# A change to a kernel

A Trainium2 kernel in raw Bass. Each change is traced through the code before it is run; then its result is given, and at the end why.

## The inputs

From the reference program:

~~~python
D_MODEL = 1024
BATCH = 1
SEQ = 256
DEPTH = 2
FOX_HEADS = 8
FOX_HEAD_DIM = 64
MLA_HEADS = 8
MLA_Q_RANK = 256
MLA_KV_RANK = 128
MLA_NOPE_DIM = 64
MLA_ROPE_DIM = 32
MLA_V_DIM = 64
ROPE_THETA = 10000.0
DN_HEADS = 8
DN_HEAD_DIM = 64
DN_CONV_WIDTH = 4
DN_CHUNK = 64
D_FF = 2816
Q_BLOCK = 128
N_BRANCH = 3
NORM_EPS = 1e-6
FOX_WIDTH = FOX_HEADS * FOX_HEAD_DIM
MLA_QK_DIM = MLA_NOPE_DIM + MLA_ROPE_DIM
MLA_WIDTH = MLA_HEADS * MLA_V_DIM
DN_WIDTH = DN_HEADS * DN_HEAD_DIM
IN_WIDTHS = (FOX_WIDTH, FOX_WIDTH, FOX_WIDTH, FOX_HEADS,
             MLA_Q_RANK, MLA_KV_RANK, MLA_ROPE_DIM,
             DN_WIDTH, DN_WIDTH, DN_WIDTH, DN_WIDTH, DN_HEADS, DN_HEADS,
             N_BRANCH * D_MODEL)
N_IN = sum(IN_WIDTHS)
CTX_LEN = 256
GRID_W = 64
HEAD_DIM = 64
AXIS_DIM = HEAD_DIM // 2
ATTN_WIDTH = D_MODEL // 2
N_Q_HEADS = ATTN_WIDTH // HEAD_DIM
N_KV_HEADS = N_Q_HEADS // 4
KV_WIDTH = N_KV_HEADS * HEAD_DIM
FOURIER_WIDTH = D_MODEL // 4
FOURIER_GROUP = 64
def setup_inputs(seed=0):
    out = dict(first_inputs(seed))
    for name, value in second_inputs(seed + 1).items():
        if name != "x":
            out[name + "_2"] = value
    return out
def setup_inputs(seed=0):
    import zlib
    import numpy as np
    out = dict(_drawn_inputs(seed))
    spreads = {}
    factors = {'mla_q_norm': 3.885,
     'ctx_2': 3.888,
     'norm1_g_2': 8.0,
     'norm2_g_2': 4.58,
     'q_norm_g_2': 8.0,
     'k_norm_g_2': 8.0,
     'gmlp_v_g_2': 8.0,
     'b_spatial_2': 8.0}
    for name, (base, spread) in spreads.items():
        noise = np.random.default_rng([zlib.crc32(name.encode()), seed]).standard_normal(out[name].shape)
        drawn = base * np.exp(spread * noise) if base else spread * noise
        out[name] = jnp.asarray(drawn.astype(out[name].dtype))
    for name, factor in factors.items():
        out[name] = (out[name] * factor).astype(out[name].dtype)
    return out
~~~

## The kernel

This version passes the check below. Parts that the changes do not touch are left out, as marked.

~~~python
from contextlib import ExitStack
import numpy as np
import concourse.bass as bass
from concourse import mybir
F32 = mybir.dt.float32
BF16 = mybir.dt.bfloat16
I32 = mybir.dt.int32
ALU = mybir.AluOpType
ACT = mybir.ActivationFunctionType
AX_X = mybir.AxisListType.X
EXP_LN = "natural_log_exp_and_others"
P = 128
T = 256
TT = T // P
D = 1024
KD = D // P
DEPTH = 2
# ... lines 18 to 25 left out
CHUNK = 64
# ... lines 27 to 42 left out
TWO_UP, TWO_DOWN = 8, 8
# ... lines 44 to 64 left out
    seen, unit, out = {}, 0, {}
    for n, (name, width, units) in enumerate(groups):
        i = seen.get(name, 0)
        seen[name] = i + 1
# ... lines 69 to 76 left out
MUS = {"one": 2 * FFN_MU, "ctx": TWO_MU, "twoa": TWO_MU, "two": TWO_MU}
# ... lines 78 to 81 left out
    return sum(PIECES.get(g[0], 1) for g in groups[s::SLOTS])
def loads_before(groups, n):
    return sum(PIECES.get(g[0], 1) for g in groups[n % SLOTS:n + 1:SLOTS])
def stream_places(parts):
    out, seen, at = {}, {}, 0
    for name, width in parts:
        i = seen.get(name, 0)
        seen[name] = i + 1
# ... lines 90 to 162 left out
    at, out, uses = 0, {}, [0, 0, 0]
# ... lines 164 to 181 left out
NV = 102
# ... lines 183 to 195 left out
    def __init__(self, handle, counts, first=0):
        counts.setdefault("twoa", counts.get("two", 0))
        self.handle, self.counts, self.start, at = handle, counts, {}, first
        for sec, (turns, _) in SECTIONS.items():
            self.start[sec] = at
            at += turns * counts.get(sec, 0)
    def at(self, c, k):
        return self.handle, self.counts.get(c.sec, 0) * c.turn + (self.start[c.sec] + k)
class Place:
    def __init__(self, sec, turn=0):
        self.sec, self.turn = sec, turn
def build(nc, stream, x_in, ctx_in, cond, positions, vec1, vec2, bada, consts, tables, out):
    with ExitStack() as ctx:
        def sb(name, shape, dt=F32):
            return ctx.enter_context(nc.sbuf_tensor(name, shape, dt))
        def sem(name):
            return ctx.enter_context(nc.semaphore(name))
        def signal(name, first=0, **counts):
            return Signal(sem(name), counts, first)
        slot = [sb(f"weights{s}", [P, FULL]) for s in range(SLOTS)]
        xT = sb("residual", [P, KD, T])
        act = sb("normed", [P, KD, T])
        hT = sb("hidden", [P, KF2, T])
        sq = sb("squares", [P, KD, T])
        part = sb("square_sums", [P, T])
        rstd = sb("rstd", [P, T])
        sg = sb("silu_gate", [P, 2, T])
        vec = sb("vectors", [P, NV])
# ... lines 224 to 273 left out
        h_turned = {"one": qkv[:, 10:12, :], "two": qkv[:, 8:12, :].rearrange("p (t a) j -> p t (a j)", t=TT)}
# ... lines 275 to 303 left out
        spot = ctx.enter_context(nc.psum_tensor("spots", [P, 6, 512], F32))
# ... lines 305 to 308 left out
        w_bank, v_bank = spot[:, 4, 0:T], spot[:, 5, 0:T]
# ... lines 310 to 317 left out
        p1_done, p2_done, p4_done, p5_done, p6_done, p7_done = (signal(f"product{i}_done", **MUS) for i in (1, 2, 4, 5, 6, 7))
        p3_done = signal("product3_done", SLOTS, **MUS)
        sums_made = signal("weight_sums_made", **{k: 4 * n for k, n in MUS.items()})
        c1_kept, u2_kept, u4_kept = (signal(f"{n}_kept", **MUS) for n in ("c1", "u2", "u4"))
        c11_made, c21_made = (signal(f"{n}_made", 1, **MUS) for n in ("c11", "c21"))
        c22_made = signal("c22_made", **MUS)
        x_taken = signal("chain_bank_taken", 2, **MUS)
        x_diffs = signal("input_differences_made", one=8, ctx=4, two=4)
        hidden_made = signal("hidden_made", one=2 * FFN_UP, ctx=TWO_UP, two=TWO_UP)
        low_made = signal("low_tiles_made", one=2, ctx=1, two=1)
        squares = signal("squares_made", one=3, ctx=1, twoa=2, two=1)
# ... lines 329 to 334 stand in the diff
        final_squares, final_sums, final_rstd = sem("final_squares_made"), sem("final_squares_summed"), sem("final_rstd_made")
        keys_loaded = sem("second_key_weights_loaded")
        kv_scaled, kv_normed = sem("second_key_input_scaled"), sem("second_key_input_normed")
        normed = signal("tile_normed", one=3 * KD, ctx=2 * KD, two=2 * KD)
# ... lines 339 to 344 stand in the diff
        lat_made = signal("latents_normed", one=1)
        rows_abs = signal("rows_abs_made", one=1)
        rows_exp = signal("rows_exp_made", one=1)
# ... lines 348 to 361 left out
        qk_scaled = signal("qk_normed", ctx=1, twoa=2, two=1)
# ... lines 363 to 384 left out
        def unit(c, name, i, part=0):
# ... lines 386 to 400 left out
        def main(c):
            return c.sec in ("twoa", "two")
        def key_unit(c, part):
            return unit(c, "out", 1, 2)[0] if part else unit(c, "fg", 0, 2)[0]
        def pieces(c):
# ... lines 406 to 411 stand in the diff
            return (Place("one", c.turn - 1), 2) if c.turn else (Place("load"), 0)
        def ada_units(c, which):
            return ADA_AT if which else ADA_FIRST
        def last_layer(c):
            return c.sec == "one" and c.turn == DEPTH - 1
        def mu_half(c, k):
            return 4 if (c.sec != "one" or k < FFN_UP) else DOWN_HALF[(k - FFN_UP) % 3]
        def mu_up(c):
            return FFN_UP if c.sec == "one" else TWO_UP
# ... lines 421 to 427 left out
        def by_tokens(c, k):
            return k < mu_up(c)
# ... lines 430 to 437 left out
        def mu_bank(c, which, k):
            return lin[:, (k + 1 + which) % 2 if c.sec == "one" else k % 2, 0:T]
# ... lines 440 to 443 left out
        def _(sp):
            sp.dma_start(xT[:, 0:4, :], x_in[:, 0:4, :]).then_inc(x_here[0], 16)
            sp.sem_inc(p3_done.handle, SLOTS)
            sp.sem_inc(x_taken.handle, 2)
            for signal_ in (*lin_taken, *spot_taken, spot_ready, c11_made, c21_made):
                sp.sem_inc(signal_.handle, 1)
            base = 0
            for sec, (turns, groups) in SECTIONS.items():
# ... lines 452 to 457 left out
                def before(c, n):
# ... lines 459 to 465 left out
                def load_keys():
                    sp.wait_ge(*p3_done.at(Place("ctx"), TWO_UP + 7))
# ... lines 468 to 516 left out
                else:
                    for l in range(turns):
                        for n in range(len(groups)):
                            load(n, l * size + base, before(Place(sec, l), n))
                            if (sec, l, n) == ("one", 0, 1):
                                load_small()
                base += turns * size
            c = Place("two")
            sp.wait_ge(*x_taken.at(c, TWO_UP + 4))
# ... lines 526 to 528 left out
            sp.wait_ge(*x_taken.at(c, TWO_MU))
# ... lines 530 to 532 left out
        def _(pool):
            def keep(c, l):
                pool.wait_ge(*spot_use(c, ("kdup", 0)))
                pool.tensor_copy(k_ctx[:, l], keys[:, :, T:]).then_inc(kept.handle, 1)
                pool.wait_ge(*taken(c, unit(c, "kuv", 0, 1)[0]))
                pool.tensor_copy(v_ctx[:, l], vals[:, TT:, :]).then_inc(kept.handle, 1)
# ... lines 539 to 549 stand in the diff
            pool.dma_start(tbl[:, 0:NB], tables).then_inc(tables_here, 16)
            pool.wait_ge(*normed.at(Place("ctx"), 1))
            pool.dma_start(vec_k, vec2[1]).then_inc(vec_b_here.handle, 16)
            keep(Place("ctx"), 0)
# ... lines 554 to 565 stand in the diff
                n = GROUP[c.sec][name, i][0]
                pe.wait_ge(*loaded[n % SLOTS].at(c, (turns + loads_before(SECTIONS[c.sec][1], n)) * 16))
                return slot[n % SLOTS]
            def free_unit(c, u, before=0):
                pe.wait_ge(*lin_taken[u % 2].at(c, before + u // 2))
# ... lines 571 to 583 left out
            def sum_begun(c):
                banks = free_spot(c, ("sum", 1))
                pe.wait_ge(*res_sums.at(c, 2))
                pe.matmul(banks[:, 0, 0:T], ones[:, :], part[:, :], start=True, stop=False, skip_group_check=True)
            def square_sums(c, i):
                banks = free_spot(c, ("sum", i))
                if (c.sec, i) == ("ctx", 2):
                    pe.wait_ge(final_sums, 1)
                    pe.matmul(banks[:, 0, 0:T], ones[:, :], act[:, 0, :], start=True, stop=False)
# ... lines 593 to 604 stand in the diff
                    late = (6, 7, 4, 5)
                if c.sec == "one" or i != 1:
                    mm = pe.matmul(banks[:, 0, 0:T], ones[:, :], ctx_part if context else part[:, :], start=True, stop=not late,
                                   skip_group_check=True)
                for n, kt in enumerate(late):
                    if c.sec == "load":
                        pe.wait_ge(*res_squares.at(c, 2))
                    elif c.sec == "cload":
# ... lines 613 to 622 stand in the diff
            def ada_sums(c, i):
                banks = free_spot(c, ("ada", i))
                pe.wait_ge(cond_made, 1)
# ... lines 626 to 632 left out
            def multiply(c, which):
                count, up = MUS[c.sec] // len(MU_GROUP[c.sec]), mu_up(c)
                base = count * which
                norms = 2 * KD * which if c.sec == "one" else KD
                before = (which or c.sec != "one")
                pe.wait_ge(*lin_taken[0].at(c, halves[c.sec] if before else 0))
                if not (c.sec == "one" and which):
                    pe.wait_ge(*lin_taken[1].at(c, halves[c.sec] if before else 0))
                pe.wait_ge(*spot_taken[2].at(c, SPOT_USES[c.sec][2] if before else 0))
                def quarter(dst, weights, n, moving, first, rows_=False):
                    if rows_:
                        for kt in range(n):
                            mm = pe.matmul(dst.rearrange("p (m c) -> p m c", m=2), moving(kt), weights[:, :, kt, :], start=(first and kt == 0),
                                           stop=(kt == n - 1), skip_group_check=True)
                        return mm
                    for m in range(2):
                        for kt in range(n):
                            mm = pe.matmul(dst[:, m * P:m * P + P], weights[:, m, kt, :], moving(kt),
                                           start=(first and m == 0 and kt == 0), stop=(kt == n - 1), skip_group_check=True)
                    return mm
                def normed_tile(k, kt, tile):
                    if k == 0:
                        whole = kt >= 4 and c.sec == "one" and c.turn and not which
                        pe.wait_ge(*normed.at(c, norms + (KD if whole else kt + 1)))
                    return tile
                def raw(k):
                    n_group = MU_GROUP[c.sec][which] + k
                    opening = (c.sec, c.turn, n_group) == ("one", 0, 0)
                    if opening:
# ... lines 662 to 665 left out
                    moving = mu_moving(c, which, k)
                    if k >= up:
                        units = DOWN_HALF if c.sec == "one" else (2,) * 4
                        chunk = (k - up) % len(units)
                        pe.wait_ge(*hidden_made.at(c, up * which + sum(units[:chunk + 1])))
                    pe.wait_ge(*x_taken.at(c, base + k - 1))
                    if k == 1 and c.sec == "one" and which:
                        pe.wait_ge(*lin_taken[1].at(c, halves[c.sec]))
                    quarter(mu_bank(c, which, k), a11, n, lambda kt: normed_tile(k, kt, moving(kt)[0][:, 0:P]), True, by_tokens(c, k)
                            ).then_inc(p1_done.handle, 1)
                    if opening:
                        pe.wait_ge(piece_here[1], 16)
# ... lines 678 to 698 stand in the diff
                def end(k):
# ... lines 700 to 705 stand in the diff
                    pe.wait_ge(*sums_made.at(c, 4 * (base + k) + 4))
                    quarter(mu_bank(c, which, k), a12, n, lambda kt: moving(kt)[1][:, P:T], False, by_tokens(c, k)
                            ).then_inc(p3_done.handle, 1)
                raw(0)
                for k in range(count):
# ... lines 711 to 713 left out
                    if (c.sec, k) == ("ctx", FINAL_SUM):
                        square_sums(c, 2)
                    if k + 1 < count:
                        raw(k + 1)
                    elif c.sec in ("ctx", "twoa"):
                        sum_begun(c)
                    end(k)
                if c.sec == "twoa" or (which and last_layer(c)):
                    pe.wait_ge(*c21_made.at(c, base + count))
                    square_sums(c, 2 if c.sec == "one" else 1)
                    if c.sec == "one":
                        square_sums(Place("cload"), 0)
            def plain(c, name, i, part):
# ... lines 727 to 730 left out
                if name == "lat":
                    pe.wait_ge(*x_taken.at(c, FFN_MU - 1 + part))
                    for m in range(2):
                        for n, kt in enumerate((0, 1, 2, 3, 6, 7, 4, 5)):
                            if (part, m) == (0, 0):
                                pe.wait_ge(*normed.at(c, KD + n + 1))
# ... lines 737 to 743 stand in the diff
                    for kt in range(KD):
                        mm = pe.matmul(dst, act[:, kt, part * P:part * P + P], w[:, kt * 512:kt * 512 + 512],
                                       start=(kt == 0), stop=(kt == KD - 1))
# ... lines 747 to 756 left out
            def dense_part(c, name, i, part, first, end):
# ... lines 758 to 760 left out
                for quarter in range(first, end):
                    m, k0 = quarter // 2, 4 * (quarter % 2)
# ... lines 763 to 823 left out
            def turn(c, i):
# ... lines 825 to 1199 left out
            def two(c, order):
                for step, i in order:
# ... lines 1202 to 1208 left out
                    elif step == "csum":
                        pe.wait_ge(*c21_made.at(Place("ctx"), TWO_MU))
# ... lines 1211 to 1231 left out
        def _(act_e):
            e_ = act_e
            def activate(dst, src, func, **kw):
                return nc.scalar.activation(dst, src, func, **kw)
            def wait_spot(c, step, i=0):
                n, banks, s = spot_of(c, step, i)
                e_.wait_ge(*spot_ready.at(c, n + 1))
                return banks, spot_taken[s].handle
            def wait_unit(c, u, before=0):
                e_.wait_ge(*lin_ready.at(c, before + u + 1))
# ... lines 1242 to 1246 left out
            def square_piece(c, k):
                e_.drain()
                e_.wait_ge(*taken(c, pieces(c)[k]))
                activate(sq[:, 2 * k:2 * k + 2, :], residual(c)[0][:, 2 * k:2 * k + 2, :], ACT.Square
                         ).then_inc(res_squares.handle, 1)
            def res_root(c, i, here=False):
                if not here:
                    e_.preload_act_table_set(EXP_LN)
                banks, free = wait_spot(c, ("sum", i))
                root(ctx_rstd if last_layer(c) and i == 2 else residual(c)[1][:, :], banks[:, 0, 0:T], 1.0 / D, free).then_inc(res_rstd.handle, 1)
            def two_halves(tile):
                return tile.rearrange("p (m t) -> p m t", m=2)
            def keep_raw(c, which, base, k):
                e_.wait_ge(*p1_done.at(c, base + k + 1))
                activate(c1s[k % 2], mu_bank(c, which, k), ACT.Copy).then_inc(c1_kept.handle, 1)
            def load_ada(c, i):
# ... lines 1263 to 1266 left out
                elif c.turn:
                    last_ada = SPOT["one"]["ada", 2 * ADAS - 1][0][0]
                    e_.wait_ge(*spot_ready.at(Place("one", c.turn - 1), last_ada + 1))
                places_, size = STREAM["one"]
                e_.dma_start(vqv[:, :], stream[bass.ds(c.turn * size + places_["ada", i], P * FULL)].rearrange(
                    "(p w) -> p w", p=P)).then_inc(ada_loaded.handle, 16)
            def multiply(c, which):
                count, up = MUS[c.sec] // len(MU_GROUP[c.sec]), mu_up(c)
                base = count * which
                downs = len(DOWN_HALF) if c.sec == "one" else 4
                first = c.sec == "one"
                def keep_c1(k):
                    keep_raw(c, which, base, k)
                def gate_half(k, t, src):
                    activate(sg[:, t, :], src, ACT.Silu, scale=token_rstd[:, t:t + 1]).then_inc(gate_made.handle, 1)
                def move_blocks(k):
                    e_.wait_ge(*h_made.at(c, up * which + k + 1))
# ... lines 1284 to 1290 stand in the diff
                e_.drain()
                if c.sec == "twoa":
                    shifts(c, 1, range(4))
# ... lines 1294 to 1299 left out
                if c.sec == "one" and not which:
                    res_root(*input_sum(c, which))
                    if c.turn == 0:
                        e_.wait_ge(cond_here, 16)
                        activate(cond_s, cond_s, ACT.Silu).then_inc(cond_made, 1)
                for k in range(count):
                    e_.wait_ge(*p6_done.at(c, base + k + 1))
                    activate(u2s[k % 2], mu_bank(c, which, k), ACT.Copy).then_inc(u2_kept.handle, 1)
                    if (c.sec, k) == ("ctx", NEXT_NORM + 1):
                        shifts(Place("twoa"), 0, range(4))
                    if by_tokens(c, k) and first:
                        if k:
                            e_.wait_ge(*h_made.at(c, up * which + k))
                        else:
                            e_.wait_ge(*token_rstds.at(c, which + 1))
                        e_.wait_ge(*c11_made.at(c, base + k + 1))
                        gate_half(k, 0, c11)
                    e_.wait_ge(*p5_done.at(c, base + k + 1))
                    activate(u4s[k % 2], mu_bank(c, which, k), ACT.Copy).then_inc(u4_kept.handle, 1)
# ... lines 1319 to 1336 left out
                    if (c.sec, k) == ("ctx", FINAL_SUM):
                        e_.preload_act_table_set(EXP_LN)
                        banks, free = wait_spot(c, ("sum", 2))
                        root(rstd[:, :], banks[:, 0, 0:T], 1.0 / D, free).then_inc(final_rstd, 1)
                    if (c.sec, k) == ("ctx", NEXT_NORM + 1):
                        shifts(Place("twoa"), 0, range(4, KD))
                    if last_layer(c) and which and k == CONTEXT_AT:
# ... lines 1344 to 1346 left out
                    if k < up:
                        if c.sec == "one":
                            e_.wait_ge(*p3_done.at(c, base + k + 1))
                            gate_half(k, 1, mu_bank(c, which, k))
# ... lines 1351 to 1357 stand in the diff
                        e_.wait_ge(*x_taken.at(c, base + up + downs))
                        activate(sq[:, 0:4, :], residual(c)[0][:, 0:4, :], ACT.Square).then_inc(res_squares.handle, 1)
                if c.sec == "two":
                    return
                if last_layer(c) and which:
                    e_.preload_act_table_set(EXP_LN)
                e_.wait_ge(*low_made.at(c, which + 1))
                activate(sq[:, 6:8, :], residual(c)[0][:, 6:8, :], ACT.Square).then_inc(res_squares.handle, 1)
                e_.wait_ge(*x_taken.at(c, base + count))
                activate(sq[:, 4:6, :], residual(c)[0][:, 4:6, :], ACT.Square).then_inc(res_squares.handle, 1)
                if c.sec == "twoa" or (c.sec == "one" and (not which or last_layer(c))):
                    res_root(c, (2 * which) if c.sec == "one" else 1, last_layer(c) and which)
# ... lines 1370 to 1401 left out
            def lat_squares(c):
# ... lines 1403 to 1405 left out
                activate(sq[:, 0:3, :], lat[:, 0:3, :], ACT.Square).then_inc(squares.handle, 1)
            def latnorm(c):
                banks, free = wait_spot(c, ("latnorm", 0))
                activate(sg[:, 0, :], banks[:, 0, 0:T], ACT.Ln, scale=1.0 / 256, bias=EPS)
                activate(sg[:, 1, :], banks[:, 0, T:2 * T], ACT.Ln, scale=1.0 / P, bias=EPS).then_inc(free, 1)
                e_.drain()
                activate(sg[:, :, :], sg[:, :, :], ACT.Exp, scale=-0.5).then_inc(rstds.handle, 1)
            def rows(c):
                e_.wait_ge(*vec_here.at(c, 16))
# ... lines 1415 to 1424 left out
            def scores(c, i):
                banks, free = wait_spot(c, ("scores", i))
                e_.wait_ge(*max_made.at(c, i + 1))
                if i >= 2:
                    e_.wait_ge(*spot_ready.at(c, SPOT[c.sec]["turn", i - 2][0][0] + 1))
                for e in range(2):
                    for t, cols_ in enumerate((slice(0, P), slice(P, P + T))):
                        ins = activate(prob[:, i % 2, e, cols_], banks[:, e, cols_], ACT.Exp,
                                       bias=mx[:, i % 2, t, e:e + 1], accum_out=rs[:, i % 2, t, e:e + 1])
                ins.then_inc(free, 1)
            def turn(c, i):
# ... lines 1436 to 1471 left out
            def gate(c, i):
# ... lines 1473 to 1478 left out
                for m in range(2):
                    col = V_BGATE + 2 * i + m
                    ins = activate(gt[:, i % 2, m, :], src[:, m * T:m * T + T], ACT.Sigmoid, bias=vec[:, col:col + 1])
# ... lines 1482 to 1551 left out
            def scores_two(c, i):
# ... lines 1553 to 1557 left out
                for e in range(2):
                    ins = activate(prob2[:, i % 2, e, 0:n], banks[:, e, 0:n], ACT.Exp,
# ... lines 1560 to 1630 left out
        def _(ve):
            def wait_spot(c, step, i=0):
                n, banks, s = spot_of(c, step, i)
                ve.wait_ge(*spot_ready.at(c, n + 1))
                return banks, spot_taken[s].handle
# ... lines 1636 to 1648 left out
            def add_squares(c, i, k):
                for kt in range(max(2 * k, 1), 2 * k + 2):
# ... lines 1651 to 1653 left out
                    ins = ve.tensor_tensor(part[:, :], sq[:, 0, :] if kt == 1 else part[:, :], sq[:, kt, :], ALU.add)
# ... lines 1655 to 1661 left out
            def ada_bias(c, i):
# ... lines 1663 to 1667 left out
                turned = ada_s[:, i % 2, 0:P].rearrange("p (m j) -> p m j", m=4)[:, :, 0:2]
# ... lines 1669 to 1687 left out
            def folded_angles():
# ... lines 1689 to 1695 left out
                ve.tensor_scalar(angle[:, 1, :], angle[:, 1, :], -1.0, QUARTER_TURN, ALU.mult, ALU.add).then_inc(turn_here, 1)
# ... lines 1697 to 1707 left out
            def early_sums(c, which, k):
                n_group = MU_GROUP[c.sec][which] + k
                a11, _, a21, a22 = mu_quarters(c, which, k)
                ve.wait_ge(*loaded[n_group % SLOTS].at(c, loads_before(SECTIONS[c.sec][1], n_group) * 16))
                ve.tensor_tensor(mu_sum(c, k), a21, a22, ALU.add).then_inc(sums_made.handle, 1)
                ve.tensor_tensor(a21, a11, a21, ALU.subtract).then_inc(sums_made.handle, 1)
            def multiply(c, which):
                count, up = MUS[c.sec] // len(MU_GROUP[c.sec]), mu_up(c)
                base = count * which
# ... lines 1717 to 1720 left out
                def sum_two(k):
                    a11 = mu_quarters(c, which, k)[0]
                    ve.drain()
                    ve.wait_ge(*p1_done.at(c, base + k + 1))
                    ve.tensor_tensor(a11, mu_sum(c, k), a11, ALU.subtract).then_inc(sums_made.handle, 1)
                def sum_four(k):
                    a11, a12, _, _ = mu_quarters(c, which, k)
                    ve.drain()
                    ve.wait_ge(*p2_done.at(c, base + k + 1))
                    ve.tensor_tensor(a12, a12, a11, ALU.subtract).then_inc(sums_made.handle, 1)
                def add_to(tiles, tok, src, m0):
                    if first:
                        return ve.scalar_tensor_tensor(res[:, m0:m0 + tiles, tok], src, 0.5, res[:, m0:m0 + tiles, tok],
                                                       ALU.mult, ALU.add)
                    for m in range(tiles):
                        ins = ve.scalar_tensor_tensor(res[:, m0 + m, tok], src[:, m, :], cur_of[c.sec][:, 40 + m0 + m:41 + m0 + m],
                                                      res[:, m0 + m, tok], ALU.mult, ALU.add)
                    return ins
# ... lines 1739 to 1744 stand in the diff
                    ve.wait_ge(*vec_here.at(c, 16))
                    ve.wait_ge(x_here[0], 16)
                    gained(act, V_FFN1, range(4))
# ... lines 1748 to 1759 left out
                else:
                    norm_two(c, 1, range(7))
                    ve.wait_ge(*normed.at(c, KD + 4))
                    first_difference()
                    norm_two(c, 1, range(7, KD))
# ... lines 1765 to 1779 stand in the diff
                    ve.tensor_tensor(h1[:, d, :], a[:, :, tok1], a[:, :, tok0], ALU.subtract)
                    ve.tensor_tensor(a[:, :, tok1], b[:, :, tok1], a[:, :, tok1], ALU.subtract)
                    ve.drain()
                    ve.tensor_tensor(h2[:, d, :], b[:, :, tok1], h1[:, d, :], ALU.subtract)
                    ve.drain()
                    ve.tensor_tensor(h4[:, d, :], b[:, :, tok0], h2[:, d, :], ALU.subtract).then_inc(hidden_made.handle, 1)
                def token_factors():
# ... lines 1787 to 1791 left out
                    ve.tensor_reduce(token_rstd, diagonal, AX_X, ALU.add).then_inc(token_rstds.handle, 1)
                for k in range(count):
                    x_bank = mu_bank(c, which, k)
                    m0 = 4 * ((k - up) // downs)
                    ve.wait_ge(*p2_done.at(c, base + k + 1))
                    ve.wait_ge(*c1_kept.at(c, base + k + 1))
                    ve.tensor_tensor(c11, w_bank, c1s[k % 2], ALU.add).then_inc(c11_made.handle, 1)
# ... lines 1799 to 1805 left out
                    ve.wait_ge(*u4_kept.at(c, base + k + 1))
                    ve.wait_ge(*p7_done.at(c, base + k + 1))
                    ve.tensor_tensor(c2_tok[:, 1, :] if k < up else c2[:, :, tok1], v_bank if k < up else halves_of(v_bank),
                                     u4s[k % 2] if k < up else halves_of(u4s[k % 2]), ALU.add).then_inc(c22_made.handle, 1)
# ... lines 1810 to 1815 left out
                    ve.wait_ge(*u2_kept.at(c, base + k + 1))
                    ve.wait_ge(*p4_done.at(c, base + k + 1))
                    ve.tensor_tensor(c2_tok[:, 0, :] if k < up else c2[:, :, tok0], v_bank if k < up else halves_of(v_bank),
                                     u2s[k % 2] if k < up else halves_of(u2s[k % 2]), ALU.add).then_inc(c21_made.handle, 1)
                    if k + 1 < count:
                        sum_four(k + 1)
                    if k >= up:
                        ve.drain()
                        ins = add_to(2, slice(0, T), c2, m0 + 2)
                        if k == count - 1:
                            ins.then_inc(low_made.handle, 1)
# ... lines 1827 to 1832 left out
                        ve.wait_ge(*p3_done.at(c, base + k + 1))
                        add_to(2, tok1, halves_of(x_bank), m0).then_inc(x_taken.handle, 1)
                        if k == up + downs and c.sec != "two":
# ... lines 1836 to 1838 left out
                            elif next_layer:
                                ve.wait_ge(*vec_here.at(next_layer, 16))
# ... lines 1841 to 1849 left out
                    elif first:
                        ve.drain()
                        for t in range(TT):
                            ve.wait_ge(*gate_made.at(c, 2 * (up * which + k) + 1 + t))
                            ins = ve.scalar_tensor_tensor(sg[:, t, :], c2_tok[:, t, :], token_rstd[:, t:t + 1], sg[:, t, :],
                                                          ALU.mult, ALU.mult)
                        ins.then_inc(x_taken.handle, 1)
                        ve.drain()
                        for t in range(TT):
                            ins = ve.transpose(h_turned["one"][:, t, :], sg[:, t, :])
                        ins.then_inc(h_made.handle, 1)
                    else:
# ... lines 1862 to 1864 left out
                        ve.drain()
                        turned = h_turned["two"]
                        ve.transpose(turned[:, 0, 0:T], c11)
# ... lines 1868 to 1874 stand in the diff
                    if (c.sec, k) == ("ctx", FINAL_AT):
                        ve.wait_ge(*res_rstd.at(c, 0))
                        for kt in range(KD):
                            ve.scalar_tensor_tensor(xT[:, kt, :], xT[:, kt, :], cst[:, C_FINAL + kt:C_FINAL + kt + 1],
                                                    rstd[:, :], ALU.mult, ALU.mult).then_inc(final_made, 1)
                    if (c.sec, k) == ("ctx", FINAL_AT + 2):
                        ve.drain()
                        ve.wait_ge(final_squares, 2)
                        ve.tensor_tensor(act[:, 0:4, :], act[:, 0:4, :], act[:, 4:8, :], ALU.add)
                        ve.drain()
                        ve.tensor_tensor(act[:, 0:2, :], act[:, 0:2, :], act[:, 2:4, :], ALU.add).then_inc(final_sums, 1)
                    if (c.sec, k) == ("ctx", NEXT_NORM):
                        ve.drain()
                        norm_two(Place("twoa"), 0)
                    if last_layer(c) and which and k == CONTEXT_AT + 1:
# ... lines 1890 to 1894 left out
                        ve.tensor_tensor(ctx_part, act[:, 0, :], act[:, 1, :], ALU.add).then_inc(res_sums.handle, 1)
# ... lines 1896 to 1913 left out
            def latnorm(c):
                ve.memset(conv_in[:, :, 0:TAPS - 1], 0.0)
                ve.wait_ge(*rstds.at(c, 1))
                for j in range(3):
                    ins = ve.scalar_tensor_tensor(latn[:, j, :], lat[:, j, :], vec[:, V_QN + j:V_QN + j + 1],
                                                  sg[:, j // 2, :], ALU.mult, ALU.mult)
                ins.then_inc(lat_made.handle, 1)
# ... lines 1921 to 1954 left out
            def qrot(c):
# ... lines 1956 to 1958 left out
                turned = hT[:, 0:4, :]
# ... lines 1960 to 1964 left out
            def scores(c, i):
                banks, _ = wait_spot(c, ("scores", i))
                for t, cols_ in enumerate((slice(0, P), slice(P, P + T))):
                    ins = ve.tensor_reduce(mx[:, i % 2, t, :], banks[:, :, cols_], AX_X, ALU.max, negate=True)
                ins.then_inc(max_made.handle, 1)
            def normalise(c, i):
# ... lines 1971 to 1973 left out
                for t, cols_ in enumerate((slice(0, P), slice(P, P + T))):
                    keys = cols_.stop - cols_.start
                    ins = ve.tensor_tensor(prob[:, i % 2, :, cols_], prob[:, i % 2, :, cols_],
# ... lines 1977 to 1981 left out
            def conv(c, name, tap):
# ... lines 1983 to 1987 left out
                for m in tiles:
                    w = vec[:, V_TAP + 12 * tap + m:V_TAP + 12 * tap + m + 1]
                    src = conv_in[:, m, tap:tap + T]
                    if tap == 0:
                        ins = ve.tensor_scalar(qkv[:, m, :], src, w, None, ALU.mult)
                    else:
                        ins = ve.scalar_tensor_tensor(qkv[:, m, :], src, w, qkv[:, m, :], ALU.mult, ALU.add)
# ... lines 1995 to 2029 left out
            def kk_decay(c, t):
# ... lines 2031 to 2033 left out
                for k in range(2):
                    own = slice(CHUNK * k, CHUNK * k + CHUNK)
                    ins = ve.tensor_tensor(m_t[own, t], wide[own, :, :, own], decays[own, t, :, :, own], ALU.mult)
# ... lines 2037 to 2069 left out
            def scan_s(c, k):
                banks, free = wait_spot(c, ("scan_s", k))
                ins = ve.tensor_copy(o_dn[:, :, k * CHUNK:(k + 1) * CHUNK],
# ... lines 2073 to 2090 left out
            def branch(c, i):
# ... lines 2092 to 2097 left out
                else:
# ... lines 2099 to 2101 left out
                    ins = ve.tensor_tensor(dst, dst, tmp, ALU.add)
# ... lines 2103 to 2105 left out
            def first_difference():
                low = act[:, 0:4, :]
# ... lines 2108 to 2176 left out
            def rest_two(c, step):
# ... lines 2178 to 2213 left out
                elif step == "spatial":
                    banks, free = wait_spot(c, (step, 0))
                    for m in range(2):
                        ins = ve.scalar_tensor_tensor(
# ... lines 2218 to 2227 left out
            def two_pass(c, order):
                n = 2 * T if main(c) else T
                for step, i in order:
# ... lines 2231 to 2250 left out
                    elif step == "out":
# ... lines 2252 to 2255 left out
                        for m in range(2):
                            ins = ve.scalar_tensor_tensor(res[:, 2 * i + m, :], src[:, m * T:m * T + T],
# ... lines 2258 to 2287 left out
        both = np.stack([gu[:, :FF].reshape(D, GU_GROUPS, 256), gu[:, FF:].reshape(D, GU_GROUPS, 256)], 2)
# ... lines 2289 to 2318 left out
    for at, name in ((V_FFN1, "ffn1_norm"), (V_MIX, "mix_norm"), (V_FFN2, "ffn2_norm"), (V_BGATE, "b_gate"),
                     (V_QN, "mla_q_norm"), (V_KVN, "mla_kv_norm")):
# ... lines 2321 to 2344 left out
    for at in (0, 16, 64, 80):
# ... lines 2346 to 2363 left out
    at = np.stack([n // 64, n % 64]).astype(np.float32)
    both = (at[:, None, :] * inv[None, :, None]).repeat(2, 0).reshape(2, 2, 16, T).reshape(HD, T)
# ... lines 2366 to 2387 left out
    two = [pack_two(i, l) for l in range(DEPTH)]
# ... lines 2389 to 2410 left out
~~~

## The check

Each version is built for the chip and then run in the instruction-level simulator with its race detector on. The run must end, and the outputs must be finite and agree with the reference within bounds. A version can fail by a data race, a semaphore race, a deadlock, NaN or inf, wrong values, a read of memory that it has not written, or a refusal by the build. The simulator fills memory that was never written with NaN and refuses most reads of bytes that still belong to an earlier tile.

## Change 1, to the kernel above

~~~diff
--- before.py
+++ after.py
@@ -329,6 +329,7 @@
         rstds = signal("rstd_made", one=4, ctx=3, twoa=4, two=3)
         res_squares = signal("residual_squares_made", load=2, one=10, ctx=7, two=7)
         res_sums = signal("residual_squares_summed", load=1, one=3, cload=1, ctx=2, two=2)
+        late_sums = signal("late_residual_squares_added", one=3)
         res_rstd = signal("residual_rstd_made", load=1, one=3, cload=1, ctx=2, two=2)
         scaled = signal("tile_scaled", ctx=2 * KD, two=2 * KD)
         final_made = sem("final_norm_made")
@@ -339,6 +340,7 @@
         mix_normed = signal("mixer_tile_normed", one=KD)
         token_rstds = signal("token_rstd_made", one=2)
         h_made = signal("hidden_blocks_turned", ctx=TWO_UP, one=2 * GU_GROUPS, two=TWO_UP)
+        h_placed = signal("hidden_blocks_placed", ctx=TWO_UP, twoa=TWO_UP, two=TWO_UP)
         h_moved = signal("hidden_blocks_moved", ctx=TWO_UP, one=2 * GU_GROUPS, two=TWO_UP)
         gate_made = signal("gate_activated", ctx=TWO_UP, one=4 * GU_GROUPS, two=TWO_UP)
         vec_here = signal("vectors_loaded", one=16)
@@ -406,6 +408,8 @@
             return [unit(c, "out", k // 2, k % 2)[0] for k in range(4)]
         def square_base(c, i):
             return (0, 3, 7)[i] if c.sec == "one" else (0, 4)[i]
+        def added_up(c, i):
+            return c.sec == "one" and not (last_layer(c) and i == 2)
         def input_sum(c, which):
             if which:
                 return c, 1
@@ -539,11 +543,40 @@
             def give(l):
                 pool.tensor_copy(keys[:, :, 0:T], k_ctx[:, l].rearrange("p a k t -> p (a k) t")).then_inc(given.handle, 1)
                 pool.tensor_copy(vals[:, 0:TT, :], v_ctx[:, l].rearrange("p a k t -> p (a k) t")).then_inc(given.handle, 1)
+            def add_late(c, i):
+                later = () if i == 1 else (4,)
+                pool.wait_ge(*res_squares.at(c, square_base(c, i) + (4 if i == 1 else 2)))
+                pool.tensor_tensor(sq[:, 6, :], sq[:, 6, :], sq[:, 7, :], ALU.add)
+                pool.drain()
+                pool.wait_ge(*res_sums.at(c, i + 1))
+                ins = pool.tensor_tensor(part[:, :], part[:, :], sq[:, 6, :], ALU.add)
+                for kt in later:
+                    pool.wait_ge(*res_squares.at(c, square_base(c, i) + 3))
+                    pool.tensor_tensor(sq[:, kt, :], sq[:, kt, :], sq[:, kt + 1, :], ALU.add)
+                    pool.drain()
+                    ins = pool.tensor_tensor(part[:, :], part[:, :], sq[:, kt, :], ALU.add)
+                ins.then_inc(late_sums.handle, 1)
+            def place(c):
+                src = h_turned["two"].rearrange("p t (m b i) -> p b t m i", b=4, i=32)
+                pool.drain()
+                for k in range(TWO_UP):
+                    pool.wait_ge(*h_made.at(c, k + 1))
+                    dst = hT[:, 4 * k:4 * k + 4, :].rearrange("p m (t a i) -> p a t m i", t=TT, i=32)
+                    for a in range(2, 4):
+                        for b in range(4):
+                            ins = pool.tensor_copy(dst[32 * b:32 * b + 32, a], src[32 * a:32 * a + 32, b])
+                    ins.then_inc(h_placed.handle, 1)
+                pool.drain()
             pool.dma_start(vec[:, :], vec1[0]).then_inc(vec_here.handle, 16)
-            for l in range(DEPTH - 1):
-                pool.wait_ge(*normed.at(Place("one", l), 3 * KD))
-                pool.dma_start(vec[:, :], vec1[bass.ds(l + 1, 1)].rearrange("a p v -> (a p) v")
-                               ).then_inc(vec_here.handle, 16)
+            for l in range(DEPTH):
+                c = Place("one", l)
+                add_late(c, 0)
+                add_late(c, 1)
+                if not last_layer(c):
+                    pool.wait_ge(*normed.at(c, 3 * KD))
+                    pool.dma_start(vec[:, :], vec1[bass.ds(l + 1, 1)].rearrange("a p v -> (a p) v")
+                                   ).then_inc(vec_here.handle, 16)
+                    add_late(c, 2)
             pool.wait_ge(*normed.at(Place("one", DEPTH - 1), 3 * KD))
             pool.dma_start(ctx_res, ctx_in).then_inc(ctx_here, 16)
             pool.dma_start(vec_b, vec2[0]).then_inc(vec_b_here.handle, 16)
@@ -554,12 +587,15 @@
             c = Place("twoa")
             pool.wait_ge(*kept.at(c, 0))
             give(slice(0, 1))
+            place(Place("ctx"))
             pool.wait_ge(*mix_made.at(c, 1))
             pool.dma_start(vec_b, vec2[1]).then_inc(vec_b_here.handle, 16)
             pool.wait_ge(*spot_use(c, ("values", 7)))
             pool.wait_ge(*spot_use(c, ("kvdup", 0)))
             pool.wait_ge(*taken(c, key_unit(c, 1)))
             give(slice(1, 2))
+            place(c)
+            place(Place("two"))
         @block.tensor
         def _(pe):
             def group(c, name, i=0, turns=0):
@@ -593,12 +629,13 @@
                     pe.matmul(banks[:, 0, 0:T], ones[:, :], act[:, 1, :], start=False, stop=True
                               ).then_inc(spot_ready.handle, 1)
                     return
-                pe.wait_ge(*res_sums.at(c, i + 1))
                 context = last_layer(c) and i == 2
-                if context:
+                if added_up(c, i):
+                    pe.wait_ge(*late_sums.at(c, i + 1))
+                else:
+                    pe.wait_ge(*res_sums.at(c, i + 1))
+                if context or added_up(c, i):
                     late = ()
-                elif (c.sec, i) == ("one", 1):
-                    late = (6, 7)
                 elif i == 0 and c.sec != "one" and c.sec != "cload":
                     late = (4, 5, 6, 7)
                 else:
@@ -613,10 +650,8 @@
                         pe.wait_ge(*res_squares.at(Place("one", DEPTH - 1), 9 + n // 2))
                     elif late[0] == 4:
                         pe.wait_ge(*res_squares.at(c, square_base(c, i) + 3 + n // 2))
-                    elif len(late) == 4:
+                    else:
                         pe.wait_ge(*res_squares.at(c, square_base(c, i) + 2 + n // 2))
-                    else:
-                        pe.wait_ge(*res_squares.at(c, square_base(c, i) + 4))
                     mm = pe.matmul(banks[:, 0, 0:T], ones[:, :], sq[:, kt, :], start=False, stop=(n == len(late) - 1),
                                    skip_group_check=True)
                 mm.then_inc(spot_ready.handle, 1)
@@ -678,21 +713,28 @@
                     pe.wait_ge(*c11_made.at(c, base + k))
                     quarter(w_bank, a12, n, lambda kt: normed_tile(k, 4 + kt, moving(kt)[1][:, 0:P]), True, by_tokens(c, k)
                             ).then_inc(p2_done.handle, 1)
-                    if k == 0 and c.sec == "one":
+                    if opening:
                         square_sums(*input_sum(c, which))
+                def seventh(k, a21, n, moving):
+                    if k == 0:
+                        pe.wait_ge(*x_diffs.at(c, 4 * which + 2))
+                        pe.wait_ge(*sums_made.at(c, 4 * (base + k) + 2))
+                    pe.wait_ge(*c21_made.at(c, base + k))
+                    quarter(v_bank, a21, n, lambda kt: moving(kt)[0][:, P:T], True, by_tokens(c, k)).then_inc(p7_done.handle, 1)
                 def middle(k):
                     (a11, _, a21, _), n = mu_quarters(c, which, k), mu_half(c, k)
                     moving, (t1, t2, _) = mu_moving(c, which, k), mu_diffs(c, k)
                     if k == 0:
-                        pe.wait_ge(*x_diffs.at(c, 4 * which + 2))
+                        seventh(k, a21, n, moving)
+                        pe.wait_ge(*x_diffs.at(c, 4 * which + 3))
                     pe.wait_ge(*c1_kept.at(c, base + k + 1))
                     pe.wait_ge(*sums_made.at(c, 4 * (base + k) + 3))
                     quarter(mu_bank(c, which, k), a11, n, lambda kt: t2[:, moving(kt)[2], :], False, by_tokens(c, k)
                             ).then_inc(p6_done.handle, 1)
-                    if k == 0:
-                        pe.wait_ge(*x_diffs.at(c, 4 * which + 4))
-                    pe.wait_ge(*c21_made.at(c, base + k))
-                    quarter(v_bank, a21, n, lambda kt: moving(kt)[0][:, P:T], True, by_tokens(c, k)).then_inc(p7_done.handle, 1)
+                    if k == 0 and c.sec == "one" and (c.turn or which):
+                        square_sums(*input_sum(c, which))
+                    if k:
+                        seventh(k, a21, n, moving)
                     pe.wait_ge(*u2_kept.at(c, base + k + 1))
                     quarter(mu_bank(c, which, k), mu_sum(c, k), n, lambda kt: t1[:, moving(kt)[2], :], False,
                             by_tokens(c, k)).then_inc(p5_done.handle, 1)
@@ -700,6 +742,8 @@
                     (_, a12, _, a22), n = mu_quarters(c, which, k), mu_half(c, k)
                     moving, (_, _, t4) = mu_moving(c, which, k), mu_diffs(c, k)
                     pe.wait_ge(*c22_made.at(c, base + k + 1))
+                    if k == 0:
+                        pe.wait_ge(*x_diffs.at(c, 4 * which + 4))
                     quarter(v_bank, a22, n, lambda kt: t4[:, moving(kt)[2], :], False, by_tokens(c, k)
                             ).then_inc(p4_done.handle, 1)
                     pe.wait_ge(*u4_kept.at(c, base + k + 1))
@@ -737,7 +781,7 @@
                             col = kt * 512 + (2 * part + m) * P
                             mm = pe.matmul(dst[:, m * T:m * T + T], w[:, col:col + P], mix_in[:, kt, :], start=(n == 0),
                                            stop=(n == KD - 1))
-                        if (part, m) == (0, 0):
+                        if (part, m) == (0, 1):
                             pe.wait_ge(*c21_made.at(c, FFN_MU))
                             square_sums(c, 0)
                 elif name == "fv":
@@ -1284,7 +1328,7 @@
                     n = 2 if first else 4
                     src = h_turned["one" if first else "two"].rearrange("p t (m b i) -> p b t m i", b=4, i=32)
                     dst = hT[:, n * k:n * k + n, :].rearrange("p m (t a i) -> p a t m i", t=TT, i=32)
-                    for a in range(4):
+                    for a in range(4 if first else 2):
                         for b in range(4):
                             ins = activate(dst[32 * b:32 * b + 32, a], src[32 * a:32 * a + 32, b], ACT.Copy)
                     ins.then_inc(h_moved.handle, 1)
@@ -1351,7 +1395,7 @@
                         else:
                             e_.wait_ge(*p3_done.at(c, base + k + 1))
                             e_.wait_ge(*h_made.at(c, k))
-                            activate(sg[:, 1, :], mu_bank(c, which, k), ACT.Relu)
+                            activate(sg[:, 1, :], mu_bank(c, which, k), ACT.Relu).then_inc(x_taken.handle, 1)
                             e_.drain()
                             activate(sg[:, 1, :], sg[:, 1, :], ACT.Square).then_inc(gate_made.handle, 1)
                     if k == up + downs and c.sec != "two":
@@ -1739,6 +1783,7 @@
                 t1, t2, t4 = x_diff
                 low, high, tok0, tok1 = act[:, 0:4, :], act[:, 4:8, :], slice(0, P), slice(P, T)
                 def second_difference():
+                    ve.tensor_tensor(low[:, :, tok1], high[:, :, tok1], low[:, :, tok1], ALU.subtract).then_inc(x_diffs.handle, 1)
                     ve.tensor_tensor(t2, high[:, :, tok1], t1, ALU.subtract).then_inc(x_diffs.handle, 1)
                 ve.drain()
                 if first and which == 0 and c.turn == 0:
@@ -1765,15 +1810,19 @@
                     ve.wait_ge(*normed.at(c, 2 * KD))
                     second_difference()
                 sum_two(0)
-                ve.tensor_tensor(low[:, :, tok1], high[:, :, tok1], low[:, :, tok1], ALU.subtract).then_inc(x_diffs.handle, 1)
                 if first and which == 0:
                     before, i = input_sum(c, which)
-                    wait_spot(before, ("sum", i))
+                    if added_up(before, i):
+                        ve.wait_ge(*late_sums.at(before, i + 1))
+                    else:
+                        wait_spot(before, ("sum", i))
                 ve.tensor_tensor(t4, high[:, :, tok0], t2, ALU.subtract).then_inc(x_diffs.handle, 1)
                 sum_four(0)
                 h1, h2, h4 = h_diff["one" if first else "two"]
                 def differences(k):
                     ve.wait_ge(*h_moved.at(c, up * which + k + 1))
+                    if not first:
+                        ve.wait_ge(*h_placed.at(c, k + 1))
                     n = 1 if first else 2
                     tiles, d = hT[:, 2 * n * k:2 * n * (k + 1), :], slice(n * k, n * (k + 1))
                     a, b = (tiles.rearrange("p (k e) t -> p e k t", e=2)[:, e] for e in range(2))
@@ -1868,7 +1917,7 @@
                         for t in range(TT):
                             ve.transpose(turned[:, t, T:2 * T], c2_tok[:, t, :])
                         ve.wait_ge(*gate_made.at(c, k + 1))
-                        ve.transpose(turned[:, 1, 0:T], sg[:, 1, :]).then_inc(x_taken.handle, 1)
+                        ve.transpose(turned[:, 1, 0:T], sg[:, 1, :])
                         ve.drain().then_inc(h_made.handle, 1)
                     if first and k in ada_units(c, which):
                         ada_bias(c, ADAS * which + ada_units(c, which).index(k))
~~~

### Trace

1. The hunks in order.
 - 329/339: new signals `late_sums` (one=3) and `h_placed` (ctx, twoa, two = TWO_UP).
 - 406: predicate `added_up`.
 - 539/554: Pool gains `add_late` (reads and writes `sq`, `part`) and `place` (reads `h_turned["two"]`, writes `hT`); the vec DMA loop is reshaped.
 - 593/613: PE `square_sums` waits `late_sums` and drops its late matmuls in "one".
 - 678/700: p7 is split out as `seventh` and runs first at k = 0; the input sum moves from `raw(0)` to after p6; new `x_diffs` thresholds.
 - 737: the sum in "lat" moves to (0, 1).
 - 1284: ACT moves blocks a = 0, 1 only outside "one".
 - 1351/1868: `x_taken` goes from the last DVE transpose to the ACT Relu.
 - 1739/1765: DVE makes the `low` difference earlier and waits `late_sums` before `t4`; `differences` also waits `h_placed`.

2. Does `add_late` use the right counts? `square_base` is 0, 3, 7. For i = 0 and 2, ACT increments at base+1 (tiles 0:4), base+2 (6:8), base+3 (4:6). Pool waits base+2 before tiles 6, 7 and base+3 before 4, 5. For i = 1 it waits 3+4 = 7, all four pieces, then adds 6 and 7. Sum 2 ends at 10, which matches one=10. The removed `late` tuples show that `part` held tiles 0–3 for i = 0, 2 and 0–5 for i = 1, so the total covers all eight tiles once. `late_sums` gets three in layer 0 and two in layer 1, where `added_up` excludes sum 2; the largest value awaited is 3·1+2 = 5.

3. Are Pool's own read-after-writes ordered? `sq[:, 6]` is written, then `pool.drain()`, then read. The first `part` add is followed by the write of `sq[:, 4]`, a drain, then the second `part` add, so that drain covers both. The Trainium skill's GPSIMD page warns that consecutive Pool instructions are no barrier between cores; here every access also keeps the same partitions. All operands are SBUF, which Pool can reach. The first `part` add waits for `res_sums` i+1, set by DVE when its part is complete.

4. Can something overwrite `sq` or `part` under Pool? PE waits `late_sums` before its single matmul, and ACT's root waits that bank, so later writers behind the root are behind Pool. DVE's `t4`, which could share `sq`, used to wait for the spot when `which == 0`; now it waits `late_sums`, incremented after Pool's last access to tiles 4–7. At `which == 1` neither version waits; the old PE read only tiles 6 and 7 there and Pool touches the same two. The suspicion closes against that footprint. The allocation of `x_diff` is left out.

5. Is Pool's order in "one" live? Layer 0: sums 0 and 1, then `normed` 24 at FFN2's start, the vec DMA, then sum 2 at FFN2's end. The DMA that the next layer waits for precedes `add_late(c, 2)`. Layer 1: sums 0 and 1, then the context loads. That is program order of the phases.

6. Are the difference thresholds right? DVE now increments t1 → 1, low → 2, t2 → 3, t4 → 4. PE waits 2 before p7, which reads low tok1; 3 before p6, which reads t2; 4 before p4, which reads t4. p5 reads t1, already passed. t2 reads high tok1 and t1, neither changed by the in-place low write. p1 reads tok0 of low, so writing tok1 before `sum_two` waits `p1_done` does no harm. The printed `normed` 2·KD wait precedes the low write, covering its operands.

7. p7 at k = 0 also needs `a21`. `early_sums` increments twice, the second with a21, and PE waits `4 * (base + k) + 2`. `sum_two` and `sum_four` write a11 and a12 only. v_bank is free by `c21_made` base+0 and `spot_taken[2]`. For k ≥ 1 the order p6, p7, p5 is unchanged and the p6 wait for sums +3 covers a21.

8. Does the moved sum hang? Take layer 1, which = 0. PE: p1, p2, p7, p6, then the sum. p6 needs `c1_kept` from ACT. ACT's root stands just before its k loop, and the loop begins with a wait for p6; `keep_c1(0)` is not printed between the root and the loop, so it lies before the root. DVE supplies low, t2 and `sum_two` before its `late_sums` wait, so p6 can run. Then the sum, the root and the u2 copy proceed. For which = 1, the place of ACT's root of sum 1 is in left-out lines. If it stood before `keep_c1(0)`, PE would wait for c1 before giving the sum; no printed line shows that.

9. Does the sum's bank meet v_bank, now holding p7? The sum uses `banks[:, 0]` of its slot; v_bank is `spot[:, 5]`, w_bank `spot[:, 4]`. The previous code ran this sum while p2 already stood in w_bank, so a slot whose first bank is 4 would have destroyed p2. The PSUM page confines a start's clearing to its own bank. At turn 0, which 0, `opening` sums in `raw(0)` and the middle's condition is false; every other (turn, which) takes the middle. Each sum is taken once, provided group 0 is the first, as `opening` implies.

10. The "lat" move: all `normed` waits sit in (0, 0) and already ran before the old place of the sum. m = 1 writes the other half of the same `dst`, so nothing new is waited for.

11. `place`: src a = 2, 3 and ACT a = 0, 1 fill different column blocks of each hT tile, and b = 0…3 covers all partitions. For k = 0 tiles 0–3, k = 4 tiles 16–19, k = 7 tiles 28–31, as ACT. The operands are [32, 2, 4, 32], starting at multiples of 32 through dim 0. The increment rides on the eighth copy; each core takes instructions in order and completion needs all eight cores, so it covers the earlier seven. PE's down products read hT only behind `hidden_made`, whose `differences` waits `h_moved` and, outside "one", `h_placed`.

12. May DVE overwrite `h_turned["two"]` while Pool reads? The transposes of k+1 need `h_placed` k+1 first. The only printed wait is in `differences(k)`, whose call lines are left out. The printed "one" branch transposes with no `h_moved` wait of its own, which fits a call to `differences(k-1)` earlier in the iteration; it does not prove it. No printed line shows an overwrite without the wait.

13. Pool order in the second part: give(0), place(ctx), `mix_made` of twoa, give(1), place(twoa), place(two). The waits before place(twoa) concern the attention and "out" units of twoa, ahead of its FFN by name; the step lists are left out. `h_placed` rises 8, 16, 24 in section order.

14. `x_taken` from two engines: in ctx, ACT increments for k = 0–7, DVE from k = 8. Could DVE's eighth-index take meet a wait meant for ACT's take 7? `raw(9)` waits for take 7 and precedes `end(8)`, whose p3 DVE needs for take 8. They are ordered. Relu is the reader of the chain bank, so its completion frees it. The next Relu into `sg[:, 1]` waits `h_made` k, after the transposes.

15. Weighed: no printed line gives a certain fault. The riskiest new access is Pool's write of `sq`/`part`, closed by `late_sums` before PE's matmul and DVE's `t4`. The remaining doubts are a hang if ACT roots sum 1 before keeping c1, and step 12's overwrite; both rest on unseen lines. The forecast is a pass.

Verdict before the run: it passes the check (chance of passing: 66 in 100).

### Result

The version passed the check. It also gave the right result on a Trainium2 chip.

## Why change 1 passed

A near version failed with a data race:

~~~text
RaceCondition: Serialization hazard (Pool instruction with Q7 core 4 reading SBUF partitions 64-79 then Pool instruction with Q7 core 0 reading SBUF partitions 64-79): the earlier instruction is Pool instruction #31 and engine Pool is only synchronized with Pool instructions through #29 when the current instruction issues; two Q7 cores both reading, or both writing, the same 16 SBUF partitions at the same time can corrupt data and hang the Pool engine (seen on trn2 hardware). Make the Pool engine wait for the earlier instruction's completion before it issues the current one.
Earlier instruction:
[cut]
~~~

From that version to this one:

~~~diff
--- before.py
+++ after.py
@@ -559,4 +559,5 @@
             def place(c):
                 src = h_turned["two"].rearrange("p t (m b i) -> p b t m i", b=4, i=32)
+                pool.drain()
                 for k in range(TWO_UP):
                     pool.wait_ge(*h_made.at(c, k + 1))
@@ -566,4 +567,5 @@
                             ins = pool.tensor_copy(dst[32 * b:32 * b + 32, a], src[32 * a:32 * a + 32, b])
                     ins.then_inc(h_placed.handle, 1)
+                pool.drain()
             pool.dma_start(vec[:, :], vec1[0]).then_inc(vec_here.handle, 16)
             for l in range(DEPTH):
~~~

The riskiest new code is `place`, because it mixes Pool copies that start at different partitions with full-width Pool copies.

Its first copy reads `src[32 * a:32 * a + 32, b]` with a = 2. That operand starts at partition 64, so core 0 reads 64–79. A full-width copy starts at 0, so core 4 reads 64–79 there. In program order `place(Place("ctx"))` follows `give(slice(0, 1))`, whose printed copies are not cut by partition.

The near version's message names this pattern: core 4, then core 0, both reading 64–79, with Pool synchronized with itself only through #29 when the earlier access is #31. Instruction #31 is likely a `give` copy; the printed part of the message does not name it. `pool.wait_ge(*h_made.at(c, k + 1))` did not order the pair.

The added `pool.drain()` before the loop does. The one after the loop protects the opposite order, 32-partition copies before a later full-width `give`; omitting it alone is not run.

Inside the loop no drain is needed for this hazard. Every operand starts at a multiple of 32 and spans 32 partitions, so each group of 16 always falls to the same core, 0 or 1.

The rule comes from the message. The GPSIMD page states the related point that consecutive Pool instructions are no barrier between cores.

The trace in hindsight. No false statement was found. The pass was forecast without the deciding check. Step 11 examined the starts at multiples of 32 and the increment after eight copies, but did not count cores from those starts or mention the two drains. Step 3 cited the barrier warning only for `add_late`, whose operands are full-width. Step 15 ranked the `sq`/`part` write first, whereas the near run raced in Pool copies that the drains of `place` separate. The hang doubt of step 8 and the overwrite doubt of step 12 rested on left-out lines; the clean run shows neither occurring. Steps 4, 9 and 13 also leaned on unprinted allocations or orders.

To carry over. When Pool copies starting at partition 32, 64 or 96 are added beside full-width Pool copies, count the Q7 cores from each operand's start and look for a Pool completion wait or drain at each switch between the two kinds.
